# A change to a kernel

A Trainium2 kernel in Tile. Each change is traced through the code before it is run; then its result is given, and at the end why.

## The inputs

From the reference program:

~~~python
D_MODEL = 1024
BATCH = 1
SEQ = 256
DEPTH = 2
MIX_WIDTH = D_MODEL
GDN_HEADS = 4
GDN_HEAD_DIM = 128
GDN_WIDTH = GDN_HEADS * GDN_HEAD_DIM
GDN_CONV = 4
GDN_CHUNK = 64
NSA_HEADS = 8
NSA_KV_HEADS = 2
NSA_HEAD_DIM = 64
NSA_WIDTH = NSA_HEADS * NSA_HEAD_DIM
NSA_KV_WIDTH = NSA_KV_HEADS * NSA_HEAD_DIM
CMP_LEN = 32
CMP_STRIDE = 16
CMP_HIDDEN = 2 * NSA_HEAD_DIM
SEL_BLOCK = 64
N_SELECT = 16
WINDOW = 512
Q_BLOCK = 128
ROPE_THETA = 500000.0
ROT_DIM = NSA_HEAD_DIM // 4
D_FF = 2816
N_ADA = 9
NORM_EPS = 1e-6
IN_SIZES = (3 * GDN_WIDTH, GDN_WIDTH, GDN_HEADS, GDN_HEADS,
            NSA_WIDTH, NSA_KV_WIDTH, NSA_KV_WIDTH, NSA_KV_WIDTH,
            NSA_KV_WIDTH, NSA_KV_WIDTH, NSA_KV_WIDTH, 3 * NSA_HEADS)
IN_WIDTH = sum(IN_SIZES)
kernel_name = "hybrid_gdn_nsa_macaron_adaln"
~~~

The reference program's inputs, by name, type and shape:

~~~text
x: float32 [1, 256, 1024]
c: float32 [1, 1024]
positions: int32 [1, 256]
ada_w: float32 [2, 1024, 9216]
ada_b: float32 [2, 9216]
norm_g: float32 [2, 3, 1024]
ffn_w_in: float32 [2, 2, 1024, 5632]
ffn_w_out: float32 [2, 2, 2816, 1024]
mix_w_in: float32 [2, 1024, 3360]
gdn_conv_w: float32 [2, 4, 1536]
gdn_a_log: float32 [2, 4]
gdn_dt_bias: float32 [2, 4]
gdn_norm_g: float32 [2, 128]
cmp_pe_k: float32 [2, 32, 64]
cmp_w1_k: float32 [2, 2048, 128]
cmp_w2_k: float32 [2, 128, 64]
cmp_pe_v: float32 [2, 32, 64]
cmp_w1_v: float32 [2, 2048, 128]
cmp_w2_v: float32 [2, 128, 64]
nsa_norm_g: float32 [2, 64]
mix_w_out: float32 [2, 1024, 1024]
final_norm_g: float32 [1024]
~~~

## The kernel

This version passes the check below. Parts that the changes do not touch are left out, as marked.

~~~python
from contextlib import ExitStack
import concourse.bass as bass
import concourse.tile as tile
from concourse import mybir
from concourse._compat import with_exitstack
F32 = mybir.dt.float32
F32R = mybir.dt.float32r
BF16 = mybir.dt.bfloat16
I32 = mybir.dt.int32
U8 = mybir.dt.uint8
AF = mybir.ActivationFunctionType
OP = mybir.AluOpType
AX = mybir.AxisListType
PSUM = bass.MemoryType.PSUM
D = 1024
T = 256
DEPTH = 2
KT = 8
DFF = 2816
NF = 22
INW = 3360
GH = 4
NEG = -1.0e30
EPS = 1e-6
C_ID, C_U, C_W, C_Z, C_BO, C_INV, C_CM, C_LV, C_END = 0, 128, 256, 384, 640, 768, 776, 904, 1032
def const_arrays():
    import numpy as np
    p = np.arange(128)
    c = np.zeros((128, C_END), np.float32)
    c[:, C_ID:C_ID + 128] = np.eye(128)
    c[:, C_U:C_U + 128] = p[:, None] <= p[None, :]
    c[:, C_W:C_W + 128] = p[:, None] > p[None, :]
    c[:, C_Z + 127] = 1.0
    c[:64, C_BO] = 1.0
    c[64:, C_BO + 1] = 1.0
    c[:, C_INV:C_INV + 8] = np.power(np.float32(500000.0), -np.arange(8, dtype=np.float32) * np.float32(0.125))
    n = np.arange(32)
    for b in range(2):
        t = b * 128 + p
        ok = (n[None, :] < 15) & (16 * n[None, :] + 31 <= t[:, None])
        for g in range(2):
            o = C_CM + b * 64 + g * 32
            c[:, o:o + 32] = np.where(ok, 0.0, NEG)
    x = p[:, None] ^ p[None, :]
    lev = np.floor(np.log2(np.maximum(x, 1))) + 1
    c[:, C_LV:C_LV + 128] = lev * np.sign(p[:, None] - p[None, :])
    return c
@with_exitstack
def kernel_body(ctx: ExitStack, tc: tile.TileContext, A: dict, out: bass.AP, dbg=None):
    nc = tc.nc
    V, S, G, PE = nc.vector, nc.scalar, nc.gpsimd, nc.tensor
    dbg = dbg or {}
    cst = ctx.enter_context(tc.tile_pool(name="cst", bufs=1))
    wp = ctx.enter_context(tc.tile_pool(name="wp", bufs=1))
    work = ctx.enter_context(tc.tile_pool(name="work", bufs=1))
    hpool = work
    ps = ctx.enter_context(tc.tile_pool(name="ps", bufs=1, space=PSUM))
    def fr(ap):
        return ap.bitcast(F32)
    def dram(name, off, ap):
        a = A[name]
        return bass.AP(tensor=a.tensor, offset=a.offset + off, ap=ap)
    def acc():
        return ps.tile([128, 512], F32, tag="acc", name="acc", bufs=4)
    def sm():
        return ps.tile([128, 512], F32, tag="sm", name="sm", bufs=4)
    def show(name, ap):
        if name in dbg:
            nc.sync.dma_start(dbg[name], ap)
    CC = cst.tile([128, C_END], F32, name="CC")
    nc.sync.dma_start(CC, A["cst"])
    ident = CC[:, C_ID:C_ID + 128]
    U1 = CC[:, C_U:C_U + 128]
    W1 = CC[:, C_W:C_W + 128]
    BO = CC[:, C_BO:C_BO + 128]
    rt_ = work.tile([128, 4, 128], F32, tag="hh", name="rows")
    rows = [rt_[:, i] for i in range(4)]
    R0 = {"c": (0, 8), "g": (8, 48), "fin": (56, 8), "gdn": (64, 2), "nsa": (66, 4)}
    r0 = rows[0]
    nc.sync.dma_start(r0[0:8], dram("c", 0, [[128, 8], [1, 128]]))
    nc.sync.dma_start(r0[8:56], dram("norm_g", 0, [[128, 48], [1, 128]]))
    nc.sync.dma_start(r0[56:64], dram("final_norm_g", 0, [[128, 8], [1, 128]]))
    nc.sync.dma_start(r0[64:66], dram("gdn_norm_g", 0, [[128, 2], [1, 128]]))
    for g in range(2):
        nc.sync.dma_start(r0[66:68, g * 64:(g + 1) * 64], dram("nsa_norm_g", 0, [[64, 2], [1, 64]]))
    for l in range(DEPTH):
        nc.sync.dma_start(r0[68 + 16 * l:84 + 16 * l], dram("cmp_pe_k", l * 2048, [[128, 16], [1, 128]]))
        nc.sync.dma_start(rows[3][96 + 16 * l:112 + 16 * l], dram("cmp_pe_v", l * 2048, [[128, 16], [1, 128]]))
    for l in range(DEPTH):
        nc.sync.dma_start(rows[1 + l][0:72], dram("ada_b", l * 9 * D, [[128, 72], [1, 128]]))
    nc.sync.dma_start(rows[3][0:96], dram("gdn_conv_w", 0, [[128, 96], [1, 128]]))
    items = []
    def w_item(name, dma, subs):
        items.append(("w", name, dma, subs))
    def a_item(l, p):
        items.append(("a", (l, p), None, None))
    def full(raw, shape, pat):
        n = 1
        for s in shape:
            n *= s
        v = raw[:, :n]
        return v.rearrange(f"p ({pat}) -> p {pat}", **dict(zip(pat.split(), shape)))
    def ffn_in_items(l, i):
        for u in range(11):
            def dma(raw, u=u):
                r = full(raw, (8, 2, 256), "k s c")
                for s in range(2):
                    nc.sync.dma_start(r[:, :, s, :], dram("ffn_w_in", (l * 2 + i) * D * 2 * DFF + s * DFF + u * 256,
                                                [[2 * DFF, 128], [128 * 2 * DFF, 8], [1, 256]]))
            subs = [(lambda raw, j=j: full(raw, (8, 2, 256), "k s c")[:, :, :, j * 128:(j + 1) * 128], (8, 2, 128), "k s c")
                    for j in range(2)]
            w_item(("fi", l, i, u), dma, subs)
    def ffn_out_items(l, i):
        for u in range(4):
            for kh in range(2):
                def dma(raw, u=u, kh=kh):
                    r = full(raw, (11, 256), "k c")
                    nc.sync.dma_start(r, dram("ffn_w_out", (l * 2 + i) * DFF * D + kh * 11 * 128 * D + u * 256,
                                              [[D, 128], [128 * D, 11], [1, 256]]))
                subs = [(lambda raw, j=j: full(raw, (11, 256), "k c")[:, :, j * 128:(j + 1) * 128], (11, 128), "k c")
                        for j in range(2)]
                w_item(("fo", l, i, u, kh), dma, subs)
    def mix_in_items(l):
        def unit(tag, c0, n, by_k):
            def dma(raw):
                nc.sync.dma_start(full(raw, (8, n), "k c"), dram("mix_w_in", l * D * INW + c0,
                                                         [[INW, 128], [128 * INW, 8], [1, n]]))
            if by_k:
                subs = [(lambda raw, j=j: full(raw, (8, n), "k c")[:, 4 * j:4 * j + 4, :], (4, n), "k c") for j in range(2)]
            else:
                subs = [(lambda raw, j=j: full(raw, (8, n), "k c")[:, :, j * n // 2:(j + 1) * n // 2], (8, n // 2), "k c")
                        for j in range(2)]
            w_item((tag, l), dma, subs)
# ... lines 134 to 138 left out
        unit("z", 1536, 512, False)
        def dma(raw):
            r = full(raw, (2, 16, 128), "y k c")
            for y, nm in enumerate("kv"):
                nc.sync.dma_start(r[:, y], dram(f"cmp_w1_{nm}", l * 2048 * 128, [[128, 128], [128 * 128, 16], [1, 128]]))
        items.append(("c", ("cw", l), dma, None))
    def mix_out_items(l):
        for u in range(2):
            def dma(raw, u=u):
                r = full(raw, (8, 512), "k c")
                nc.sync.dma_start(r[:, 0:4], dram("mix_w_out", l * D * D + u * 512, [[D, 128], [128 * D, 4], [1, 512]]))
                for g in range(2):
                    nc.sync.dma_start(r[g * 64:(g + 1) * 64, 4:8],
                                      dram("mix_w_out", l * D * D + (512 + g * 256) * D + u * 512,
                                           [[D, 64], [64 * D, 4], [1, 512]]))
            subs = [(lambda raw, j=j: full(raw, (8, 512), "k c")[:, :, j * 256:(j + 1) * 256], (8, 256), "k c")
                    for j in range(2)]
            w_item(("mo", l, u), dma, subs)
    def build_items():
        nonlocal items
        order = []
        for l in range(DEPTH):
            for f in (lambda: ffn_in_items(l, 0), lambda: ffn_out_items(l, 0), lambda: mix_in_items(l),
                      lambda: mix_out_items(l), lambda: ffn_in_items(l, 1), lambda: ffn_out_items(l, 1)):
                f()
        ws, items = items, []
        for p in range(4):
            a_item(0, p)
        ada = [(0, p) for p in range(4, 18)] + [(1, p) for p in range(18)]
        at = {}
        for n, p in enumerate(ada[:8]):
            at.setdefault(1 + 2 * n, []).append(p)
        for n, p in enumerate(ada[8:14]):
            at.setdefault(18 + n, []).append(p)
        for n, p in enumerate(ada[14:20]):
            at.setdefault(25 + 3 * n, []).append(p)
        for n, p in enumerate(ada[20:]):
            at.setdefault(44 + 2 * n, []).append(p)
        for n, w in enumerate(ws):
            for p in at.pop(n, []):
                a_item(*p)
            items.append(w)
        assert not at
    build_items()
    RAWB, SPB = 3, 2
    st = {"dma": 0, "done": 0, "raw": {}, "made": [], "next": (0, 0), "deferred": []}
    def issue_dma():
        while st["dma"] < len(items) and st["dma"] < st["done"] + RAWB:
            kind, name, dma, _ = items[st["dma"]]
            raw = wp.tile([128, 4096], F32, tag="raw", name="raw", bufs=RAWB)
            if kind != "a":
                dma(raw)
            else:
                l, p = name
                nc.sync.dma_start(full(raw, (8, 512), "k c"), dram("ada_w", l * D * 9 * D + p * 512,
                                                           [[9 * D, 128], [128 * 9 * D, 8], [1, 512]]))
            st["raw"][st["dma"]] = raw
            st["dma"] += 1
    def produce():
        i, j = st["next"]
        issue_dma()
        kind, name, _, subs = items[i]
        if kind == "c":
            st["whole"] = (name, i, st["raw"][i])
            st["next"] = (i + 1, 0)
            return
        raw = st["raw"][i]
        if kind == "a":
            ada_piece(name, raw)
            j = 0
            n = 1
        else:
            view, shape, pat = subs[j]
            hi = wp.tile([128, 2048], F32R, tag="hi", name="hi", bufs=SPB)
            lo = wp.tile([128, 2048], F32R, tag="lo", name="lo", bufs=SPB)
            h, lw = full(hi, shape, pat), full(lo, shape, pat)
            src = view(raw)
            S.activation(h, src, AF.Copy)
            V.tensor_tensor(lw, src, fr(h), op=OP.subtract)
            st["made"].append(((name, j), h, lw))
            n = len(subs)
        if j + 1 < n:
            st["next"] = (i, j + 1)
        else:
            st["next"] = (i + 1, 0)
            del st["raw"][i]
            if "whole" not in st:
                st["done"] = i + 1
            issue_dma()
    def whole(name):
        while "whole" not in st:
            produce()
        assert st["whole"][0] == name
        return st["whole"][2]
    def whole_done():
        i = st.pop("whole")[1]
        st["done"] = st["next"][0]
        issue_dma()
    def more():
        i = st["next"][0]
        return i < len(items) and not ("whole" in st and i >= st["whole"][1] + RAWB)
    def take(name, j):
        while not st["made"]:
            produce()
        key, h, lw = st["made"].pop(0)
        assert key == (name, j), (key, name, j)
        while len(st["made"]) < SPB - 1 and more():
            produce()
        run_deferred()
        return h, lw
    def run_deferred():
        d, st["deferred"] = st["deferred"], []
        for n, f in d:
            if n <= 0:
                f()
            else:
                st["deferred"].append((n - 1, f))
    mod = [cst.tile([128, 72], F32, name=f"mod{l}") for l in range(DEPTH)]
    cond = cst.tile([128, 8], F32, name="cond")
    ncols = cst.tile([128, 100], F32, name="ncols")
    adab = [cst.tile([128, 72], F32, name=f"adab{l}") for l in range(DEPTH)]
    convw = cst.tile([128, 128], F32, name="convw")
    def small_vectors():
        p0 = sm()
        PE.transpose(p0[:, 0:100], r0[0:100, :], ident[0:100, 0:100])
        S.activation(cond, p0[:, 0:8], AF.Silu)
        V.tensor_copy(ncols, p0[:, 0:100])
        p1 = sm()
        for l in range(DEPTH):
            PE.transpose(p1[:, l * 128:l * 128 + 72], rows[1 + l][0:72, :], ident[0:72, 0:72])
        for l in range(DEPTH):
            V.tensor_copy(adab[l], p1[:, l * 128:l * 128 + 72])
        p2 = sm()
        PE.transpose(p2[:, 0:128], rows[3], ident)
        V.tensor_copy(convw, p2[:, 0:128])
    def norm_g(l, i):
        o = 8 + (l * 3 + i) * 8
        return ncols[:, o:o + 8]
    fin_g = ncols[:, 56:64]
    def ada_piece(lp, raw):
        l, p = lp
        r = full(raw, (8, 512), "k c")
        a = wp.tile([128, 512], F32, tag="ada", name="ada", bufs=2)
# ... lines 282 to 284 left out
        def fin():
            q = sm()
            for j in range(4):
                PE.matmul(q[:, 0:128], a[:, j * 128:(j + 1) * 128], CC[:, C_Z + 127 - j:C_Z + 255 - j],
                          start=(j == 0), stop=(j == 3))
            V.tensor_add(mod[l][:, 4 * p:4 * p + 4], q[:, 0:4], adab[l][:, 4 * p:4 * p + 4])
        st["deferred"].append((1, fin))
    xT = cst.tile([128, KT, T], F32, name="xT")
    ones = cst.tile([128, 128], F32, name="ones")
    V.memset(ones, 1.0)
    half = cst.tile([128, 8], F32, name="half")
    V.memset(half, -0.5)
    halfp = cst.tile([128, 8], F32, name="halfp")
    V.memset(halfp, 0.5)
    identb = cst.tile([128, 128], BF16, name="identb")
    mask_kq = cst.tile([128, 128], BF16, name="mask_kq")
    mask_qk = cst.tile([128, 128], BF16, name="mask_qk")
    cmask = cst.tile([128, 2, 64], BF16, name="cmask")
    LM = cst.tile([128, 2, 7, 128], U8, name="LM")
    def load_x():
        xr = work.tile([128, 2, D], F32, tag="hl", name="xr")
        for b in range(2):
            nc.sync.dma_start(xr[:, b], dram("x", b * 128 * D, [[D, 128], [1, D]]))
        for kk in range(4):
            q = acc()
            for k in range(2):
                for b in range(2):
                    PE.transpose(q[:, k * 256 + b * 128:k * 256 + (b + 1) * 128],
                                 xr[:, b, (2 * kk + k) * 128:(2 * kk + k + 1) * 128], ident)
            V.tensor_copy(xT[:, 2 * kk:2 * kk + 2], q.rearrange("p (k t) -> p k t", k=2))
    nst = {}
    def norm_begin():
        nst["S"] = work.tile([128, T], F32, tag="nS", name="nS")
    def norm_add(m):
        if m == 0:
            S.activation(nst["S"], xT[:, 0], AF.Square)
        else:
            sq = work.tile([128, T], F32, tag="nsq", name="nsq", bufs=2)
            S.activation(sq, xT[:, m], AF.Square)
            V.tensor_add(nst["S"], nst["S"], sq)
    def norm_cols():
        q = sm()
        for b in range(2):
            PE.matmul(q[:, b * 128:(b + 1) * 128], nst["S"][:, b * 128:(b + 1) * 128], ones, start=True, stop=True)
        v = work.tile([128, 2], F32, tag="nv", name="nv", bufs=2)
        V.tensor_scalar(v, q[:, 0:256:128], 1.0 / D, EPS, op0=OP.mult, op1=OP.add)
        r = work.tile([128, 2], F32, tag="nr", name="nr", bufs=2)
        G.tensor_tensor(r, v, half[:, 0:2], op=OP.pow)
        return r
    def norm_modulate(l, i):
        mc = mod[l][:, i * 24:(i + 1) * 24]
        am = work.tile([128, 8], F32, tag="am", name="am", bufs=2)
        V.scalar_tensor_tensor(am, mc[:, 8:16], 1.0, norm_g(l, i), op0=OP.add, op1=OP.mult)
        r = norm_cols()
        q = sm()
        for b in range(2):
            PE.matmul(q[:, b * 128:(b + 1) * 128], r[:, b:b + 1].to_broadcast([128, 128]), ident, start=True, stop=True)
        hh = work.tile([128, KT, T], F32R, tag="hh", name="hh")
        hl = work.tile([128, KT, T], F32R, tag="hl", name="hl")
        for k in range(KT):
            t = work.tile([128, T], F32, tag="nsq", name="nt", bufs=2)
            V.tensor_tensor(t, xT[:, k], q[:, 0:256], op=OP.mult)
            v = work.tile([128, T], F32, tag="nvv", name="nvv", bufs=2)
            V.tensor_scalar(v, t, am[:, k:k + 1], mc[:, k:k + 1], op0=OP.mult, op1=OP.add)
            S.activation(hh[:, k], v, AF.Copy)
            V.tensor_tensor(hl[:, k], v, fr(hh[:, k]), op=OP.subtract)
        return hh, hl
    def split_mm(o, wh, wl, xh, xl, first, last):
        PE.matmul(o, wh, xh, start=first, stop=False)
        PE.matmul(o, wh, xl, start=False, stop=False)
        PE.matmul(o, wl, xh, start=False, stop=last)
    def ffn(l, i):
        hh, hl = norm_modulate(l, 2 * i)
        with tc.tile_pool(name="ffp", bufs=1) as fp:
            ffn_body(l, i, hh, hl, fp)
    def ffn_body(l, i, hh, hl, work):
        n = 2 * i
        ah = work.tile([128, NF, T], F32R, tag="ah", name="ah")
        al = work.tile([128, NF, T], F32R, tag="al", name="al")
        for u in range(11):
            for j in range(2):
                wh, wl = take(("fi", l, i, u), j)
                q = acc()
                for s in range(2):
                    o = q[:, s * 256:(s + 1) * 256]
                    for k in range(KT):
                        split_mm(o, wh[:, k, s], wl[:, k, s], hh[:, k], hl[:, k], k == 0, k == KT - 1)
                f = 2 * u + j
                sg = work.tile([128, T], F32, tag="sg", name="sg", bufs=2)
                S.activation(sg, q[:, 0:256], AF.Silu)
                av = work.tile([128, T], F32, tag="av", name="av", bufs=2)
                V.tensor_tensor(av, sg, q[:, 256:512], op=OP.mult)
                S.activation(ah[:, f], av, AF.Copy)
                V.tensor_tensor(al[:, f], av, fr(ah[:, f]), op=OP.subtract)
        gate = work.tile([128, 8], F32, tag="gate", name="gate", bufs=2)
        V.tensor_scalar(gate, mod[l][:, n * 24 + 16:n * 24 + 24], 0.5, None, op0=OP.mult)
        norm_begin()
        for u in range(4):
            qs = [acc(), acc()]
            for kh in range(2):
                for j in range(2):
                    wh, wl = take(("fo", l, i, u, kh), j)
                    for k in range(11):
                        f = kh * 11 + k
                        split_mm(qs[j][:, 0:256], wh[:, k], wl[:, k], ah[:, f], al[:, f], f == 0, f == NF - 1)
            for j in range(2):
                m = 2 * u + j
                V.scalar_tensor_tensor(xT[:, m], qs[j][:, 0:256], gate[:, m:m + 1], xT[:, m], op0=OP.mult, op1=OP.add)
                norm_add(m)
    CS = cst.tile([128, 2, 16], F32, name="CS")
    SN = cst.tile([128, 2, 16], F32, name="SN")
    gl = cst.tile([128, DEPTH, 2, 4], F32, name="gl")
    def mix_consts():
        for s in range(7):
            for a in range(2):
                V.tensor_scalar(LM[:, a, s], CC[:, C_LV:C_LV + 128], float((s + 1) * (1 - 2 * a)), None, op0=OP.is_equal)
        for l in range(DEPTH):
            nc.sync.dma_start(gl[:, l, 0], dram("gdn_a_log", l * 4, [[0, 128], [1, 4]]))
            nc.sync.dma_start(gl[:, l, 1], dram("gdn_dt_bias", l * 4, [[0, 128], [1, 4]]))
        pi = cst.tile([128, 2], I32, name="pi")
        nc.sync.dma_start(pi, dram("positions", 0, [[1, 128], [128, 2]]))
        V.tensor_copy(identb, ident)
        V.tensor_scalar(mask_kq, W1, NEG, None, op0=OP.mult)
        up = cst.tile([128, 128], F32, name="up")
        V.tensor_sub(up, U1, ident)
        V.tensor_scalar(mask_qk, up, NEG, None, op0=OP.mult)
        V.tensor_copy(cmask, CC[:, C_CM:C_CM + 128].rearrange("p (b c) -> p b c", b=2))
        pf = cst.tile([128, 2], F32, name="pf")
        V.tensor_copy(pf, pi)
        ang = cst.tile([128, 2, 16], F32, name="ang")
        inv = CC[:, C_INV:C_INV + 8]
        for b in range(2):
            V.tensor_scalar(ang[:, b, 0:8], inv, pf[:, b:b + 1], None, op0=OP.mult)
            V.tensor_copy(ang[:, b, 8:16], ang[:, b, 0:8])
        n = cst.tile([128, 2, 16], F32, name="angn")
        big = 12582912.0
        V.tensor_scalar(n, ang, 0.15915494309189535, None, op0=OP.mult)
        V.tensor_scalar(n[:, :, 8:16], n[:, :, 8:16], 0.25, None, op0=OP.add)
        V.tensor_scalar(n, n, big, None, op0=OP.add)
        V.tensor_scalar(n, n, big, None, op0=OP.subtract)
        import numpy as np
        c1 = 6.28125
        c2 = float(np.float32(int((2 * np.pi - c1) * 2 ** 18) / 2 ** 18))
        c3 = float(np.float32(2 * np.pi - c1 - c2))
        for c in (c1, c2, c3):
            V.scalar_tensor_tensor(ang, n, -c, ang, op0=OP.mult, op1=OP.add)
        V.tensor_scalar(ang[:, :, 8:16], ang[:, :, 8:16], float(np.float32(np.pi / 2)), None, op0=OP.add)
        lim = 3.1415925
        V.tensor_scalar(ang, ang, lim, -lim, op0=OP.min, op1=OP.max)
        sc = cst.tile([128, 2, 16], F32, name="sc")
        S.activation(sc, ang, AF.Sin)
        for b in range(2):
            for h in range(2):
                V.tensor_copy(CS[:, b, 8 * h:8 * h + 8], sc[:, b, 8:16])
            V.tensor_scalar(SN[:, b, 0:8], sc[:, b, 0:8], -1.0, None, op0=OP.mult)
            V.tensor_copy(SN[:, b, 8:16], sc[:, b, 0:8])
    def token_mix(l):
        hh, hl = norm_modulate(l, 1)
        with tc.tile_pool(name="mxp", bufs=1) as mp:
            y = mix_body(l, hh, hl, mp)
        mix_out(l, *y)
    def mix_body(l, hh, hl, work):
        outer = hpool
        M = {}
        w2 = work.tile([128, 2, 64], F32, tag="w2", name="w2")
        for nm in "kv":
            nc.sync.dma_start(w2[:, "kv".index(nm)], dram(f"cmp_w2_{nm}", l * 128 * 64, [[64, 128], [1, 64]]))
        ba = work.tile([128, 2, 8], F32, tag="ba", name="ba")
        qn = work.tile([128, 2, 4, 2, 64], F32, tag="qn", name="qn")
        kn = work.tile([128, 2, 4, 2, 64], F32, tag="kn", name="kn")
        vp = work.tile([128, 2, 2, 2, 128], F32, tag="vp", name="vp")
        gr = work.tile([128, 2, 8, 3], F32, tag="gr", name="gr")
        G.memset(vp, 0.0)
        qkv = work.tile([128, 12, T], F32, tag="qkv", name="qkv")
        sz = work.tile([128, 4, T], F32, tag="sz", name="sz")
        def ytiles():
            if "y" not in M:
                M["y"] = (outer.tile([128, KT, T], F32R, tag="hh", name="yh"), outer.tile([128, KT, T], F32R, tag="hl", name="yl"))
            return M["y"]
        def nat(tag, n):
            qs = [acc(), acc()]
            for j in range(2):
                wh, wl = take((tag, l), j)
                for b in range(2):
                    t = slice(b * 128, (b + 1) * 128)
                    for k in range(4):
                        split_mm_nat(qs[b][:, :n], hh[:, 4 * j + k, t], hl[:, 4 * j + k, t], wh[:, k], wl[:, k],
                                     j == 0 and k == 0, j == 1 and k == 3)
            return qs
        def split_mm_nat(o, xh, xl, wh, wl, first, last):
            PE.matmul(o, xh, wh, start=first, stop=False)
            PE.matmul(o, xh, wl, start=False, stop=False)
            PE.matmul(o, xl, wh, start=False, stop=last)
        def proj_t(tag, j):
            wh, wl = take((tag, l), j)
            q = acc()
            for c in range(2):
                o = q[:, c * 256:(c + 1) * 256]
                for k in range(KT):
                    cs = slice(c * 128, (c + 1) * 128)
                    split_mm(o, wh[:, k, cs], wl[:, k, cs], hh[:, k], hl[:, k], k == 0, k == KT - 1)
            return q
        def main():
# ... lines 488 to 494 left out
            for u in range(3):
                for j in range(2):
                    q = proj_t(f"qkv{u}", j)
                    for c in range(2):
                        m = 4 * u + 2 * j + c
                        cx = work.tile([128, T + 3], F32, tag="cx", name="cx", bufs=2)
# ... lines 501 to 530 left out
        beta = work.tile([128, 2, 4], F32, tag="beta", name="beta")
        gg = work.tile([128, 2, 4], F32, tag="gg", name="gg")
        def small(name):
            return work.tile([128, 2, 4], F32, tag="s_" + name, name=name)
        def beta_g():
# ... lines 536 to 539 left out
            nea = work.tile([128, 4], F32, tag="s_nea", name="nea")
# ... lines 541 to 560 left out
            V.scalar_tensor_tensor(gg, p, -1.0, nea[:, None, :].to_broadcast([128, 2, 4]), op0=OP.mult, op1=OP.mult)
        def bc(ap, n):
            return ap[:, :, None].to_broadcast([ap.shape[0], ap.shape[1], n])
        def gdn():
# ... lines 565 to 567 left out
            def sums(src, o):
                sq = work.tile([128, 4, T], F32, tag="gm", name="sq")
                S.activation(sq, src, AF.Square)
                for b in range(2):
                    q = sm()
                    for h in range(4):
                        PE.matmul(q[:, h * 128:(h + 1) * 128], sq[:, h, b * 128:(b + 1) * 128], ones, start=True, stop=True)
                    V.tensor_scalar(o[:, b], q[:, 0:512:128], EPS, None, op0=OP.add)
# ... lines 576 to 587 left out
            gm = work.tile([128, 2, 4, 128], F32, tag="gm", name="gm")
            for b in range(2):
                V.tensor_tensor(gm[:, b], U1[:, None, :].to_broadcast([128, 4, 128]), bc(gg[:, b], 128), op=OP.mult)
            dec = work.tile([128, 4, 3, 128], F32, tag="dec", name="dec")
# ... lines 592 to 602 left out
            NT = work.tile([128, 2, 4, 128], F32, tag="NT", name="NT")
            MT = work.tile([128, 4, 128], F32, tag="MT", name="MT")
            AT = dec.rearrange("p h c t -> p h (c t)")
# ... lines 606 to 616 left out
            vs = work.tile([128, 2, 4, 128], F32, tag="vs", name="vs")
# ... lines 618 to 623 left out
            TVP = work.tile([128, 3, 2, 4, 128], F32, tag="qkv", name="TVP")
            Tt, Vt, Pt = TVP[:, 0], TVP[:, 1], TVP[:, 2]
            def lm(a, s):
                return LM[:, a, s][:, None, :].to_broadcast([128, 4, 128])
# ... lines 628 to 657 left out
            uu = work.tile([128, 2, 4, 128], F32, tag="NT", name="uu")
# ... lines 659 to 675 left out
            osq = work.tile([128, 4, T], F32, tag="gm", name="osq")
# ... lines 677 to 710 left out
        def nsa():
            while not M.get("nat"):
                yield "wait"
            ge = work.tile([128, 2, 8, 3], F32, tag="ge", name="ge")
# ... lines 715 to 717 left out
            t1 = work.tile([128, 2, 8, 16], F32, tag="rt1", name="rt1")
            t2 = work.tile([128, 2, 8, 16], F32, tag="rt2", name="rt2")
            def rope(x, nh, b):
                c = CS[:, b][:, None, :].to_broadcast([128, nh, 16])
                s1 = SN[:, b, 0:8][:, None, :].to_broadcast([128, nh, 8])
                s2 = SN[:, b, 8:16][:, None, :].to_broadcast([128, nh, 8])
                a, d = t1[:, b, 0:nh], t2[:, b, 0:nh]
                V.tensor_tensor(a, x[:, :, 0:16], c, op=OP.mult)
                V.tensor_tensor(d[:, :, 0:8], x[:, :, 8:16], s1, op=OP.mult)
                V.tensor_tensor(d[:, :, 8:16], x[:, :, 0:8], s2, op=OP.mult)
                V.tensor_tensor(x[:, :, 0:16], a, d, op=OP.add)
# ... lines 729 to 733 left out
            qT = work.tile([128, 4, T], F32, tag="qT", name="qT")
# ... lines 735 to 741 left out
            KB = work.tile([128, 2, 2, T], F32, tag="KB", name="KB")
# ... lines 743 to 753 left out
            for kind, pe in ((0, r_pe_k(l)), (1, r_pe_v(l))):
# ... lines 755 to 757 left out
                a = work.tile([128, 2, 128], F32, tag="cA", name="cA")
# ... lines 759 to 761 left out
                blk = work.tile([128, 16, 2, 32], F32, tag="blk", name="blk")
# ... lines 763 to 771 left out
                hd = work.tile([64, 128], F32, tag="hid", name="hid")
# ... lines 773 to 775 left out
                hid[kind] = work.tile([128, 64], F32, tag=f"hT{kind}", name="hT")
# ... lines 777 to 779 left out
            KC = work.tile([128, 64], F32, tag="KC", name="KC")
            G.memset(KC, 0.0)
            VC = work.tile([64, 128], F32, tag="VC", name="VC")
# ... lines 783 to 793 left out
            ptT = work.tile([128, 2, 512], F32, tag="blk", name="ptT")
# ... lines 795 to 798 left out
            for b in range(2):
# ... lines 800 to 804 left out
                mx = work.tile([128, 8], F32, tag="cmx", name="cmx")
# ... lines 806 to 808 left out
                pc = work.tile([128, 8, 32], F32, tag="pc", name="pc")
                V.tensor_tensor(pc, qv, bc(mx, 32), op=OP.subtract)
                S.activation(pc, pc, AF.Exp, scale=scale)
                sc_ = work.tile([128, 8], F32, tag="csm", name="csm")
# ... lines 813 to 822 left out
                pct = work.tile([64, 512], F32, tag="pct", name="pct")
                S.activation(pct, q[0:64], AF.Copy)
                O = ps.tile([128, 512], F32, tag="sm", name="O", bufs=4)
                PE.matmul(O, VC, pct, start=True, stop=False, skip_group_check=True)
                yield
                for r in range(4):
                    banks = [[(0, 0), (1, 0)]] if b == 0 else [[(0, 0), (0, 1)], [(1, 0), (1, 1)]]
                    for bi, parts in enumerate(banks):
                        q = acc()
                        p = work.tile([128, 512], F32, tag="p", name="p", bufs=2)
# ... lines 833 to 842 left out
                        mx = work.tile([128, 4], F32, tag="mx", name="mx", bufs=2)
                        V.tensor_reduce(mx[:, 0:ng], q.rearrange("p (x k) -> p x k", x=ng), axis=AX.X, op=OP.max)
                        V.tensor_scalar(mx[:, 0:ng], mx[:, 0:ng], -scale, None, op0=OP.mult)
                        su = work.tile([128, 4], F32, tag="su", name="su", bufs=2)
# ... lines 847 to 873 left out
                oo = work.tile([128, 2, 512], F32, tag="qn", name="oo")
# ... lines 875 to 880 left out
                st_ = work.tile([128, 4, 2], F32, tag="nst", name="nst")
                V.tensor_scalar(st_, q.rearrange("p (r c) -> p r c", r=4)[:, :, 0:2], 1.0 / 64, EPS, op0=OP.mult, op1=OP.add)
                rs = work.tile([128, 8], F32, tag="nrs", name="nrs")
                G.tensor_tensor(rs, st_.rearrange("p r g -> p (r g)"), half, op=OP.pow)
                yield
                rb = work.tile([128, 4, 2, 64], F32, tag="kn", name="nrb")
# ... lines 887 to 904 left out
    def mix_out(l, yh, yl):
        norm_begin()
        for u in range(2):
            for j in range(2):
                wh, wl = take(("mo", l, u), j)
                q = acc()
                for c in range(2):
                    m = 4 * u + 2 * j + c
                    o = q[:, c * 256:(c + 1) * 256]
                    cs = slice(c * 128, (c + 1) * 128)
                    for k in range(KT):
                        split_mm(o, wh[:, k, cs], wl[:, k, cs], yh[:, k], yl[:, k], k == 0, k == KT - 1)
                    V.scalar_tensor_tensor(xT[:, m], o, mod[l][:, 24 + 16 + m:24 + 17 + m], xT[:, m], op0=OP.mult, op1=OP.add)
                    norm_add(m)
    def r_pe_k(l):
        return ncols[:, 68 + 16 * l:84 + 16 * l]
    def r_pe_v(l):
        return convw[:, 96 + 16 * l:112 + 16 * l]
    issue_dma()
    small_vectors()
    load_x()
    norm_begin()
    for m in range(KT):
        norm_add(m)
    mix_consts()
    while not st["made"] and st["next"][0] < 4:
# ... lines 931 to 933 left out
    for l in range(DEPTH):
# ... lines 935 to 940 left out
    r = norm_cols()
    for kk in range(4):
        xg = work.tile([128, 2, T], F32, tag="xg", name="xg", bufs=2)
        for k in range(2):
            V.tensor_scalar(xg[:, k], xT[:, 2 * kk + k], fin_g[:, 2 * kk + k:2 * kk + k + 1], None, op0=OP.mult)
        q = acc()
        for b in range(2):
            for k in range(2):
                PE.transpose(q[:, b * 256 + k * 128:b * 256 + (k + 1) * 128], xg[:, k, b * 128:(b + 1) * 128], ident)
        for b in range(2):
            o = work.tile([128, 256], F32, tag="of", name="of", bufs=4)
            S.activation(o, q[:, b * 256:(b + 1) * 256], AF.Copy, scale=r[:, b:b + 1])
            nc.sync.dma_start(bass.AP(tensor=out.tensor, offset=out.offset + b * 128 * D + kk * 256, ap=[[D, 128], [1, 256]]), o)
_INS = ['x', 'c', 'positions', 'ada_w', 'ada_b', 'norm_g', 'ffn_w_in', 'ffn_w_out', 'mix_w_in',
        'gdn_conv_w', 'gdn_a_log', 'gdn_dt_bias', 'gdn_norm_g', 'cmp_pe_k', 'cmp_w1_k', 'cmp_w2_k',
        'cmp_pe_v', 'cmp_w1_v', 'cmp_w2_v', 'nsa_norm_g', 'mix_w_out', 'final_norm_g']
def kernel(**inputs):
# ... lines 958 to 966 left out
    for name, a in host.items():
        arrays[f"in_{name}_dram"] = a
        args[name] = nc.dram_tensor(f"in_{name}_dram", a.shape, _mybir.dt.from_np(a.dtype), kind="ExternalInput").ap()
    o = nc.dram_tensor("out_0_dram", (1, T, D), _mybir.dt.from_np(_np.dtype("float32")), kind="ExternalOutput").ap()
# ... lines 971 to 975 left out
~~~

## The check

Each version is built for the chip and then run in the instruction-level simulator with its race detector on. The run must end, and the outputs must be finite and agree with the reference within bounds. A version can fail by a data race, a semaphore race, a deadlock, NaN or inf, wrong values, a read of memory that it has not written, or a refusal by the build. The simulator fills memory that was never written with NaN and refuses most reads of bytes that still belong to an earlier tile. Tile gives a tile its slot at its first write; tiles of one tag take their slots in the order in which the code first writes them, while other ready work may be reordered; a deadlock over slots is found when the kernel is built.

## Change 1, to the kernel above

~~~diff
--- before.py
+++ after.py
@@ -22,7 +22,7 @@
 GH = 4
 NEG = -1.0e30
 EPS = 1e-6
-C_ID, C_U, C_W, C_Z, C_BO, C_INV, C_CM, C_LV, C_END = 0, 128, 256, 384, 640, 768, 776, 904, 1032
+C_ID, C_U, C_W, C_SEL, C_BO, C_INV, C_CM, C_LV, C_END = 0, 128, 256, 384, 416, 544, 552, 680, 808
 def const_arrays():
     import numpy as np
     p = np.arange(128)
@@ -30,7 +30,7 @@
     c[:, C_ID:C_ID + 128] = np.eye(128)
     c[:, C_U:C_U + 128] = p[:, None] <= p[None, :]
     c[:, C_W:C_W + 128] = p[:, None] > p[None, :]
-    c[:, C_Z + 127] = 1.0
+    c[:, C_SEL:C_SEL + 32] = p[:, None] % 32 == np.arange(32)[None, :]
     c[:64, C_BO] = 1.0
     c[64:, C_BO + 1] = 1.0
     c[:, C_INV:C_INV + 8] = np.power(np.float32(500000.0), -np.arange(8, dtype=np.float32) * np.float32(0.125))
@@ -68,27 +68,28 @@
         if name in dbg:
             nc.sync.dma_start(dbg[name], ap)
     CC = cst.tile([128, C_END], F32, name="CC")
-    nc.sync.dma_start(CC, A["cst"])
+    S.dma_start(CC, A["cst"])
     ident = CC[:, C_ID:C_ID + 128]
     U1 = CC[:, C_U:C_U + 128]
     W1 = CC[:, C_W:C_W + 128]
+    sel = CC[:, C_SEL:C_SEL + 32]
     BO = CC[:, C_BO:C_BO + 128]
     rt_ = work.tile([128, 4, 128], F32, tag="hh", name="rows")
     rows = [rt_[:, i] for i in range(4)]
     R0 = {"c": (0, 8), "g": (8, 48), "fin": (56, 8), "gdn": (64, 2), "nsa": (66, 4)}
     r0 = rows[0]
-    nc.sync.dma_start(r0[0:8], dram("c", 0, [[128, 8], [1, 128]]))
-    nc.sync.dma_start(r0[8:56], dram("norm_g", 0, [[128, 48], [1, 128]]))
-    nc.sync.dma_start(r0[56:64], dram("final_norm_g", 0, [[128, 8], [1, 128]]))
-    nc.sync.dma_start(r0[64:66], dram("gdn_norm_g", 0, [[128, 2], [1, 128]]))
+    S.dma_start(r0[0:8], dram("c", 0, [[128, 8], [1, 128]]))
+    S.dma_start(r0[8:56], dram("norm_g", 0, [[128, 48], [1, 128]]))
+    S.dma_start(r0[56:64], dram("final_norm_g", 0, [[128, 8], [1, 128]]))
+    S.dma_start(r0[64:66], dram("gdn_norm_g", 0, [[128, 2], [1, 128]]))
     for g in range(2):
-        nc.sync.dma_start(r0[66:68, g * 64:(g + 1) * 64], dram("nsa_norm_g", 0, [[64, 2], [1, 64]]))
+        S.dma_start(r0[66:68, g * 64:(g + 1) * 64], dram("nsa_norm_g", 0, [[64, 2], [1, 64]]))
     for l in range(DEPTH):
-        nc.sync.dma_start(r0[68 + 16 * l:84 + 16 * l], dram("cmp_pe_k", l * 2048, [[128, 16], [1, 128]]))
-        nc.sync.dma_start(rows[3][96 + 16 * l:112 + 16 * l], dram("cmp_pe_v", l * 2048, [[128, 16], [1, 128]]))
+        S.dma_start(r0[68 + 16 * l:84 + 16 * l], dram("cmp_pe_k", l * 2048, [[128, 16], [1, 128]]))
+        S.dma_start(rows[3][96 + 16 * l:112 + 16 * l], dram("cmp_pe_v", l * 2048, [[128, 16], [1, 128]]))
     for l in range(DEPTH):
-        nc.sync.dma_start(rows[1 + l][0:72], dram("ada_b", l * 9 * D, [[128, 72], [1, 128]]))
-    nc.sync.dma_start(rows[3][0:96], dram("gdn_conv_w", 0, [[128, 96], [1, 128]]))
+        S.dma_start(rows[1 + l][0:72], dram("ada_b", l * 9 * D, [[128, 72], [1, 128]]))
+    S.dma_start(rows[3][0:96], dram("gdn_conv_w", 0, [[128, 96], [1, 128]]))
     items = []
     def w_item(name, dma, subs):
         items.append(("w", name, dma, subs))
@@ -162,25 +163,24 @@
                       lambda: mix_out_items(l), lambda: ffn_in_items(l, 1), lambda: ffn_out_items(l, 1)):
                 f()
         ws, items = items, []
-        for p in range(4):
+        for p in (2, 3, 0):
             a_item(0, p)
-        ada = [(0, p) for p in range(4, 18)] + [(1, p) for p in range(18)]
+        items.append(ws.pop(0))
+        a_item(0, 1)
+        plan = [(2, 0, 0, 2), (5, 0, 1, 1), (8, 0, 1, 0), (12, 0, 1, 2), (15, 0, 2, 1), (26, 0, 2, 0),
+                (30, 0, 2, 2), (33, 1, 0, 1), (36, 1, 0, 0), (40, 1, 0, 2), (43, 1, 1, 1), (46, 1, 1, 0),
+                (50, 1, 1, 2), (54, 1, 2, 1), (58, 1, 2, 0), (62, 1, 2, 2)]
         at = {}
-        for n, p in enumerate(ada[:8]):
-            at.setdefault(1 + 2 * n, []).append(p)
-        for n, p in enumerate(ada[8:14]):
-            at.setdefault(18 + n, []).append(p)
-        for n, p in enumerate(ada[14:20]):
-            at.setdefault(25 + 3 * n, []).append(p)
-        for n, p in enumerate(ada[20:]):
-            at.setdefault(44 + 2 * n, []).append(p)
-        for n, w in enumerate(ws):
+        for n, l, i, j in plan:
+            for h in range(2):
+                at.setdefault(n + h, []).append((l, 6 * i + 2 * j + h))
+        for n, w in enumerate(ws, 1):
             for p in at.pop(n, []):
                 a_item(*p)
             items.append(w)
         assert not at
     build_items()
-    RAWB, SPB = 3, 2
+    RAWB, SPB, PRI = 3, 2, 600
     st = {"dma": 0, "done": 0, "raw": {}, "made": [], "next": (0, 0), "deferred": []}
     def issue_dma():
         while st["dma"] < len(items) and st["dma"] < st["done"] + RAWB:
@@ -190,8 +190,10 @@
                 dma(raw)
             else:
                 l, p = name
-                nc.sync.dma_start(full(raw, (8, 512), "k c"), dram("ada_w", l * D * 9 * D + p * 512,
-                                                           [[9 * D, 128], [128 * 9 * D, 8], [1, 512]]))
+                for h in range(2):
+                    nc.sync.dma_start(full(raw, (8, 512), "k c")[:, 4 * h:4 * h + 4],
+                                      dram("ada_w", l * D * 9 * D + h * 4 * 128 * 9 * D + p * 512,
+                                           [[9 * D, 128], [128 * 9 * D, 4], [1, 512]]))
             st["raw"][st["dma"]] = raw
             st["dma"] += 1
     def produce():
@@ -282,13 +284,19 @@
         V.tensor_scalar(a, r[:, 0], cond[:, 0:1], None, op0=OP.mult)
         for k in range(1, 8):
             V.scalar_tensor_tensor(a, r[:, k], cond[:, k:k + 1], a, op0=OP.mult, op1=OP.add)
-        def fin():
-            q = sm()
-            for j in range(4):
-                PE.matmul(q[:, 0:128], a[:, j * 128:(j + 1) * 128], CC[:, C_Z + 127 - j:C_Z + 255 - j],
-                          start=(j == 0), stop=(j == 3))
-            V.tensor_add(mod[l][:, 4 * p:4 * p + 4], q[:, 0:4], adab[l][:, 4 * p:4 * p + 4])
-        st["deferred"].append((1, fin))
+        tr = wp.tile([128, 512], F32, tag="adt", name="adt")
+        V.transpose(tr, a)
+        if p % 2 == 0:
+            st["ar"] = wp.tile([128, 2, 16], F32, tag="adr", name="adr", bufs=2)
+        V.tensor_reduce(st["ar"][:, p % 2], tr.rearrange("p (c i) -> p c i", i=32), axis=AX.X, op=OP.add)
+        if p % 2 == 1:
+            ar = st["ar"]
+            def fin():
+                q = sm()
+                for j in range(4):
+                    PE.matmul(q[32 * j:32 * j + 32, 0:8], sel, ar.rearrange("p a c -> p (a c)")[:, j::4], start=True, stop=True)
+                V.tensor_add(mod[l][:, 4 * p - 4:4 * p + 4], q[:, 0:8], adab[l][:, 4 * p - 4:4 * p + 4])
+            st["deferred"].append((1, fin))
     xT = cst.tile([128, KT, T], F32, name="xT")
     ones = cst.tile([128, 128], F32, name="ones")
     V.memset(ones, 1.0)
@@ -313,72 +321,103 @@
                                  xr[:, b, (2 * kk + k) * 128:(2 * kk + k + 1) * 128], ident)
             V.tensor_copy(xT[:, 2 * kk:2 * kk + 2], q.rearrange("p (k t) -> p k t", k=2))
     nst = {}
-    def norm_begin():
+    def norm_begin(l, i):
         nst["S"] = work.tile([128, T], F32, tag="nS", name="nS")
-    def norm_add(m):
+        nst["xa"] = work.tile([128, KT, T], F32, tag="xa", name="xa")
+        if l < DEPTH:
+            nst["am"] = work.tile([128, 8], F32, tag="am", name="am", bufs=2)
+            V.scalar_tensor_tensor(nst["am"], mod[l][:, i * 24 + 8:i * 24 + 16], 1.0, norm_g(l, i), op0=OP.add, op1=OP.mult)
+        else:
+            nst["am"] = fin_g
+    def norm_add(m, last=False):
         if m == 0:
             S.activation(nst["S"], xT[:, 0], AF.Square)
         else:
             sq = work.tile([128, T], F32, tag="nsq", name="nsq", bufs=2)
             S.activation(sq, xT[:, m], AF.Square)
-            V.tensor_add(nst["S"], nst["S"], sq)
+            if last:
+                nst["sq"] = sq
+            else:
+                V.tensor_add(nst["S"], nst["S"], sq)
+        S.activation(nst["xa"][:, m], xT[:, m], AF.Copy, scale=nst["am"][:, m:m + 1])
     def norm_cols():
         q = sm()
         for b in range(2):
-            PE.matmul(q[:, b * 128:(b + 1) * 128], nst["S"][:, b * 128:(b + 1) * 128], ones, start=True, stop=True)
+            o = q[:, b * 128:(b + 1) * 128]
+            PE.matmul(o, nst["S"][:, b * 128:(b + 1) * 128], ones, start=True, stop=False)
+            PE.matmul(o, nst["sq"][:, b * 128:(b + 1) * 128], ones, start=False, stop=True)
         v = work.tile([128, 2], F32, tag="nv", name="nv", bufs=2)
         V.tensor_scalar(v, q[:, 0:256:128], 1.0 / D, EPS, op0=OP.mult, op1=OP.add)
         r = work.tile([128, 2], F32, tag="nr", name="nr", bufs=2)
         G.tensor_tensor(r, v, half[:, 0:2], op=OP.pow)
         return r
     def norm_modulate(l, i):
-        mc = mod[l][:, i * 24:(i + 1) * 24]
-        am = work.tile([128, 8], F32, tag="am", name="am", bufs=2)
-        V.scalar_tensor_tensor(am, mc[:, 8:16], 1.0, norm_g(l, i), op0=OP.add, op1=OP.mult)
-        r = norm_cols()
-        q = sm()
-        for b in range(2):
-            PE.matmul(q[:, b * 128:(b + 1) * 128], r[:, b:b + 1].to_broadcast([128, 128]), ident, start=True, stop=True)
-        hh = work.tile([128, KT, T], F32R, tag="hh", name="hh")
-        hl = work.tile([128, KT, T], F32R, tag="hl", name="hl")
-        for k in range(KT):
-            t = work.tile([128, T], F32, tag="nsq", name="nt", bufs=2)
-            V.tensor_tensor(t, xT[:, k], q[:, 0:256], op=OP.mult)
-            v = work.tile([128, T], F32, tag="nvv", name="nvv", bufs=2)
-            V.tensor_scalar(v, t, am[:, k:k + 1], mc[:, k:k + 1], op0=OP.mult, op1=OP.add)
-            S.activation(hh[:, k], v, AF.Copy)
-            V.tensor_tensor(hl[:, k], v, fr(hh[:, k]), op=OP.subtract)
+        with tc.high_priority(offset=PRI):
+            sh = mod[l][:, i * 24:i * 24 + 8]
+            r = norm_cols()
+            q = sm()
+            for b in range(2):
+                PE.matmul(q[:, b * 128:(b + 1) * 128], r[:, b:b + 1].to_broadcast([128, 128]), ident, start=True, stop=True)
+            hh = work.tile([128, KT, T], F32R, tag="hh", name="hh")
+            hl = work.tile([128, KT, T], F32R, tag="hl", name="hl")
+            xa = nst["xa"]
+            for k in range(KT):
+                t = work.tile([128, T], F32, tag="nsq", name="nt", bufs=2)
+                V.tensor_tensor(t, xa[:, k], q[:, 0:256], op=OP.mult)
+                S.activation(hh[:, k], t, AF.Identity, bias=sh[:, k:k + 1])
+                V.scalar_tensor_tensor(hl[:, k], t, sh[:, k:k + 1], fr(hh[:, k]), op0=OP.add, op1=OP.subtract)
         return hh, hl
     def split_mm(o, wh, wl, xh, xl, first, last):
         PE.matmul(o, wh, xh, start=first, stop=False)
         PE.matmul(o, wh, xl, start=False, stop=False)
         PE.matmul(o, wl, xh, start=False, stop=last)
+    def fast_mm(o, wh, wl, xh, xl, first, last):
+        PE.matmul(o, wh, xh, start=first, stop=False, skip_group_check=True)
+        PE.matmul(o, wl, xh, start=False, stop=False, skip_group_check=True)
+        PE.matmul(o, wh, xl, start=False, stop=last, skip_group_check=True)
+    def ffn_act(work, f, q, ah, al):
+        sg = work.tile([128, T], F32, tag="sg", name="sg", bufs=2)
+        S.activation(sg, q[:, 0:256], AF.Silu)
+        av = work.tile([128, T], F32, tag="av", name="av", bufs=2)
+        V.tensor_tensor(av, sg, q[:, 256:512], op=OP.mult)
+        S.activation(ah[:, f], av, AF.Copy)
+        V.tensor_tensor(al[:, f], av, fr(ah[:, f]), op=OP.subtract)
     def ffn(l, i):
         hh, hl = norm_modulate(l, 2 * i)
         with tc.tile_pool(name="ffp", bufs=1) as fp:
             ffn_body(l, i, hh, hl, fp)
     def ffn_body(l, i, hh, hl, work):
         n = 2 * i
+        nxt = (l, 1) if i == 0 else (l + 1, 0)
         ah = work.tile([128, NF, T], F32R, tag="ah", name="ah")
         al = work.tile([128, NF, T], F32R, tag="al", name="al")
-        for u in range(11):
-            for j in range(2):
-                wh, wl = take(("fi", l, i, u), j)
+        subs = [(u, j) for u in range(11) for j in range(2)]
+        first = []
+        for u, j in subs:
+                w = take(("fi", l, i, u), j)
                 q = acc()
+                f = 2 * u + j
+                if f < 2:
+                    first.append((q, w))
+                    if f == 0:
+                        continue
+                    for k in range(KT):
+                        for qq, (wh, wl) in first:
+                            for s in range(2):
+                                fast_mm(qq[:, s * 256:(s + 1) * 256], wh[:, k, s], wl[:, k, s], hh[:, k], hl[:, k],
+                                        k == 0 and s == 0, k == KT - 1 and s == 1)
+                    for ff in range(2):
+                        ffn_act(work, ff, first[ff][0], ah, al)
+                    continue
+                wh, wl = w
                 for s in range(2):
                     o = q[:, s * 256:(s + 1) * 256]
                     for k in range(KT):
                         split_mm(o, wh[:, k, s], wl[:, k, s], hh[:, k], hl[:, k], k == 0, k == KT - 1)
-                f = 2 * u + j
-                sg = work.tile([128, T], F32, tag="sg", name="sg", bufs=2)
-                S.activation(sg, q[:, 0:256], AF.Silu)
-                av = work.tile([128, T], F32, tag="av", name="av", bufs=2)
-                V.tensor_tensor(av, sg, q[:, 256:512], op=OP.mult)
-                S.activation(ah[:, f], av, AF.Copy)
-                V.tensor_tensor(al[:, f], av, fr(ah[:, f]), op=OP.subtract)
+                ffn_act(work, f, q, ah, al)
         gate = work.tile([128, 8], F32, tag="gate", name="gate", bufs=2)
         V.tensor_scalar(gate, mod[l][:, n * 24 + 16:n * 24 + 24], 0.5, None, op0=OP.mult)
-        norm_begin()
+        norm_begin(*nxt)
         for u in range(4):
             qs = [acc(), acc()]
             for kh in range(2):
@@ -387,10 +426,11 @@
                     for k in range(11):
                         f = kh * 11 + k
                         split_mm(qs[j][:, 0:256], wh[:, k], wl[:, k], ah[:, f], al[:, f], f == 0, f == NF - 1)
-            for j in range(2):
-                m = 2 * u + j
-                V.scalar_tensor_tensor(xT[:, m], qs[j][:, 0:256], gate[:, m:m + 1], xT[:, m], op0=OP.mult, op1=OP.add)
-                norm_add(m)
+            with tc.high_priority(offset=PRI):
+                for j in range(2):
+                    m = 2 * u + j
+                    V.scalar_tensor_tensor(xT[:, m], qs[j][:, 0:256], gate[:, m:m + 1], xT[:, m], op0=OP.mult, op1=OP.add)
+                    norm_add(m, m == KT - 1)
     CS = cst.tile([128, 2, 16], F32, name="CS")
     SN = cst.tile([128, 2, 16], F32, name="SN")
     gl = cst.tile([128, DEPTH, 2, 4], F32, name="gl")
@@ -399,10 +439,10 @@
             for a in range(2):
                 V.tensor_scalar(LM[:, a, s], CC[:, C_LV:C_LV + 128], float((s + 1) * (1 - 2 * a)), None, op0=OP.is_equal)
         for l in range(DEPTH):
-            nc.sync.dma_start(gl[:, l, 0], dram("gdn_a_log", l * 4, [[0, 128], [1, 4]]))
-            nc.sync.dma_start(gl[:, l, 1], dram("gdn_dt_bias", l * 4, [[0, 128], [1, 4]]))
+            S.dma_start(gl[:, l, 0], dram("gdn_a_log", l * 4, [[0, 128], [1, 4]]))
+            S.dma_start(gl[:, l, 1], dram("gdn_dt_bias", l * 4, [[0, 128], [1, 4]]))
         pi = cst.tile([128, 2], I32, name="pi")
-        nc.sync.dma_start(pi, dram("positions", 0, [[1, 128], [128, 2]]))
+        S.dma_start(pi, dram("positions", 0, [[1, 128], [128, 2]]))
         V.tensor_copy(identb, ident)
         V.tensor_scalar(mask_kq, W1, NEG, None, op0=OP.mult)
         up = cst.tile([128, 128], F32, name="up")
@@ -465,9 +505,9 @@
             qs = [acc(), acc()]
             for j in range(2):
                 wh, wl = take((tag, l), j)
-                for b in range(2):
-                    t = slice(b * 128, (b + 1) * 128)
-                    for k in range(4):
+                for k in range(4):
+                    for b in range(2):
+                        t = slice(b * 128, (b + 1) * 128)
                         split_mm_nat(qs[b][:, :n], hh[:, 4 * j + k, t], hl[:, 4 * j + k, t], wh[:, k], wl[:, k],
                                      j == 0 and k == 0, j == 1 and k == 3)
             return qs
@@ -903,7 +943,7 @@
                     gens.remove(g)
         return M["y"]
     def mix_out(l, yh, yl):
-        norm_begin()
+        norm_begin(l, 2)
         for u in range(2):
             for j in range(2):
                 wh, wl = take(("mo", l, u), j)
@@ -914,23 +954,23 @@
                     cs = slice(c * 128, (c + 1) * 128)
                     for k in range(KT):
                         split_mm(o, wh[:, k, cs], wl[:, k, cs], yh[:, k], yl[:, k], k == 0, k == KT - 1)
-                    V.scalar_tensor_tensor(xT[:, m], o, mod[l][:, 24 + 16 + m:24 + 17 + m], xT[:, m], op0=OP.mult, op1=OP.add)
-                    norm_add(m)
+                    with tc.high_priority(offset=PRI):
+                        V.scalar_tensor_tensor(xT[:, m], o, mod[l][:, 24 + 16 + m:24 + 17 + m], xT[:, m], op0=OP.mult, op1=OP.add)
+                        norm_add(m, m == KT - 1)
     def r_pe_k(l):
         return ncols[:, 68 + 16 * l:84 + 16 * l]
     def r_pe_v(l):
         return convw[:, 96 + 16 * l:112 + 16 * l]
-    issue_dma()
     small_vectors()
     load_x()
-    norm_begin()
-    for m in range(KT):
-        norm_add(m)
-    mix_consts()
-    while not st["made"] and st["next"][0] < 4:
+    while st["next"][0] < 5:
         produce()
     while st["deferred"]:
         run_deferred()
+    norm_begin(0, 0)
+    for m in range(KT):
+        norm_add(m, m == KT - 1)
+    mix_consts()
     for l in range(DEPTH):
         ffn(l, 0)
         show(f"x{l}0", xT)
@@ -938,19 +978,19 @@
         show(f"x{l}1", xT)
         ffn(l, 1)
         show(f"x{l}2", xT)
-    r = norm_cols()
     for kk in range(4):
-        xg = work.tile([128, 2, T], F32, tag="xg", name="xg", bufs=2)
-        for k in range(2):
-            V.tensor_scalar(xg[:, k], xT[:, 2 * kk + k], fin_g[:, 2 * kk + k:2 * kk + k + 1], None, op0=OP.mult)
         q = acc()
         for b in range(2):
             for k in range(2):
-                PE.transpose(q[:, b * 256 + k * 128:b * 256 + (k + 1) * 128], xg[:, k, b * 128:(b + 1) * 128], ident)
-        for b in range(2):
-            o = work.tile([128, 256], F32, tag="of", name="of", bufs=4)
-            S.activation(o, q[:, b * 256:(b + 1) * 256], AF.Copy, scale=r[:, b:b + 1])
-            nc.sync.dma_start(bass.AP(tensor=out.tensor, offset=out.offset + b * 128 * D + kk * 256, ap=[[D, 128], [1, 256]]), o)
+                PE.transpose(q[:, b * 256 + k * 128:b * 256 + (k + 1) * 128],
+                             nst["xa"][:, 2 * kk + k, b * 128:(b + 1) * 128], ident)
+        nst[kk] = q
+    r = norm_cols()
+    for b in range(2):
+        o = work.tile([128, D], F32, tag="hh" if b else "hl", name="of")
+        for kk in range(4):
+            S.activation(o[:, kk * 256:(kk + 1) * 256], nst[kk][:, b * 256:(b + 1) * 256], AF.Copy, scale=r[:, b:b + 1])
+        nc.sync.dma_start(bass.AP(tensor=out.tensor, offset=out.offset + b * 128 * D, ap=[[D, 128], [1, D]]), o)
 _INS = ['x', 'c', 'positions', 'ada_w', 'ada_b', 'norm_g', 'ffn_w_in', 'ffn_w_out', 'mix_w_in',
         'gdn_conv_w', 'gdn_a_log', 'gdn_dt_bias', 'gdn_norm_g', 'cmp_pe_k', 'cmp_w1_k', 'cmp_w2_k',
         'cmp_pe_v', 'cmp_w1_v', 'cmp_w2_v', 'nsa_norm_g', 'mix_w_out', 'final_norm_g']
~~~

### Trace

1. Hunks in order.
- Constants: `C_Z` becomes `C_SEL` (32 wide), and later offsets shift down. `CC` loses 224 columns.
- Small loads move from the sync queue to ACT.
- `build_items`: new order, with ada pieces placed from `plan`. `PRI` is added. The ada load is split in two.
- `ada_piece`: transpose, reduce, and one `fin` per pair; tags `adt` (1) and `adr` (2).
- Norm: `xa` tile, `am` formed in `norm_begin`, and the last square kept in `nst["sq"]`. Tag `nvv` goes.
- `ffn_body`: the first two sub-blocks are interleaved through `fast_mm`.
- `nat`: the loops over k and b are swapped. High-priority scopes are added.
- Start-up order and the final output change; tags `xg` and `of` go, and `o` uses `hh`/`hl`.

2. Constant layout: SEL 384..416, BO 416..544, INV 544..552, CM 552..680, LV 680..808 = C_END. Widths 32, 128, 8, 128, 128 fit without overlap. `p[:, None] % 32 == ...` gives sel[p, r] = 1 where p mod 32 = r. The printed users of the old selector were the removed lines of `fin`.

3. Does the new ada reduction yield the same column? The Trainium skill's VectorE page says its transpose works on independent 32x32 blocks. So tr[32P+r, 32c+i] = a[32P+i, 32c+r]. The reduce over i gives ar[32P+r, c] for c = 0..15. `sel` then sums over P, leaving row r. For output quadrant j, `[:, j::4]` takes flat 16a+c = j, j+4, ..., j+28, eight values with a*4+jj as index and c = 4jj+j. Row 32j+r, index jj is thus column 32(4jj+j)+r = 128jj+32j+r of the piece, as the old matmul placed it. For p odd the target `4 * p - 4:4 * p + 4` begins at piece p-1, which is a = 0. The values agree.

4. Are those matmuls legal? Stationary [128,32], moving [128,8] with step 4, output partitions 32j..32j+31. Starts 0/32/64/96 match column tiles. Each `start=True` clears only its own quadrant, and all four quadrants are written before `q[:, 0:8]` is read. They share one row tile, so different column tiles in one bank are allowed.

5. Is each pair even first and complete? Start-up: 2, 3, 0, then a weight, then 1. `plan` positions n and n+1: 2/3, 5/6, 8/9, 12/13, 15/16, 26/27, 30/31, ... 62/63; none coincide and h runs 0 then 1. `st["ar"]` holds the right pair. `adr`: two pairs at start-up, two slots, both `fin`s run by `while st["deferred"]` before a third. `assert not at`: the last position is 63; the printed items alone are 2*(19+5+2+19) = 90, so all are popped.

6. Are modulation columns ready when first read? Scale is now read at `norm_begin`, earlier than before.
- (0,0): pieces 2,3 and 0,1 finish before `norm_begin(0, 0)`.
- (0,1) scale sits at 5/6; `norm_begin(0,1)` comes after weight 10. Gate (0,0,2) at 2/3. Shift (0,1,0) at 8/9, read after weight 18.
- (0,2) scale at 15/16, read at `mix_out`. Gate (0,1,2) at 12/13. Shift (0,2,0) at 26/27. Layer 0's mixing starts at 19; `mix_in_items` is partly left out. Its width 3360 at no more than 512 per unit needs at least 7 units, plus cw, so `mix_out` ends no sooner than 28. Piece h=1 stands before weight 27, is produced by a take's lookahead, and its `fin` runs on the next take, before `norm_modulate(0, 2)`.
- Layer 1: scale 33/34 is read around weight 39; the others precede their uses by more.

7. Does a piece lying around the `cw` item upset the raw slots? `more()` stops at whole+3 and `issue_dma` at done+3, with done held at cw. An ada item there takes one of the three slots like any other and leaves `done` alone. Consistent.

8. Can `hi`/`lo` (2 slots) deadlock? At start-up `while st["next"][0] < 5` makes both halves of weight 0: slots 0 and 1. `take(..., 0)` pops one; one remains, nothing is produced. `take(..., 1)` pops the second, then produces weight 1 half 0: a third `hi` whose first write stands in code before the matmuls reading the first. That is new. Those matmuls need hi 1, hi 2, `hh`, `hl` and two `acc` banks, none of which depends on the third `hi`. The third write is simply not ready; the matmuls are ready work and may be taken first, then the release of hi 1 frees the slot. `hh` is also written by ACT, but its writes depend on the norm, not the third tile. There is no cycle. Afterwards one made tile is kept, as in the old steady state.

9. `fast_mm` bits: for each q, k=0,s=0 has `start=True` and clears the whole 2 KiB bank. s=1,k=0 has start False on columns 256..511, whose bits are clear, so it overwrites and then accumulates. k=1..7 never start. q1 is another bank. `ffn_act` follows all eight k. Correct sums. In `nat` the two groups lie in different banks, so interleaving them is harmless.

10. Norm arithmetic: xa = x*am, t = xa*r, hh = round(t+sh), hl = (t+sh)-hh. Same mathematics. Squares: m=1..6 are added, m=7 is added by the second matmul with `start=False`. The b=1 start clears bits of a finished b=0 group, not its data. `nst["sq"]` occupies an `nsq` slot; its reader precedes the `nt` tiles, so rotation proceeds. ACT with `scale`/`bias` as [128,1] operands is a legal form. The tensor operands of the scalar_tensor_tensor are both SBUF.

11. `xa` has one slot: the next `norm_begin` follows all reads of the former in `norm_modulate`. For l = 2, `fin_g` is used. The four final `acc` tiles fill four banks, with `norm_cols` in `sm`; the last `qs` are released by the xT update that xa itself needs. `o` [128,1024] fits the 2048-element `hh`/`hl` slots, whose readers are over.

12. Space per partition: +8192 (`xa`) +2048 (`adt`) +256 (`adr`); −2048 (`nvv`) −4096 (`xg`) −4096 (`of`) −896 (`CC`). Net −640 bytes.

13. DMAs: ACT is an HWDGE issuer. The split ada load covers k 0..3 and 4..7 with offset `h * 4 * 128 * 9 * D`, so all eight rows are filled. Removing the early `issue_dma()` leaves `produce` to issue it before reading.

14. Weighing: no fault followed to an end. The riskiest accesses are the third `hi` written ahead in code of the first's readers, closed by those matmuls depending on neither it nor its slot, and columns 256..511 begun without start, closed by `k == 0 and s == 0` clearing the bank. What `tc.high_priority` does in the builder is not shown, and the Trainium skill does not say. The forecast is a pass.

Verdict before the run: it passes the check (chance of passing: 80 in 100).

### Result

The version passed the check.

## Why change 1 passed

A near version read memory that it had not written, or went out of bounds:

~~~text
RuntimeError: Attempt to read data for sbuf tensor mod0_83 (id: 8) accessed memory that's uninitialized
~~~

From that version to this one:

~~~diff
--- before.py
+++ after.py
@@ -168,14 +168,11 @@
         items.append(ws.pop(0))
         a_item(0, 1)
-        ada = [(0, p) for p in range(4, 18)] + [(1, p) for p in range(18)]
+        plan = [(2, 0, 0, 2), (5, 0, 1, 1), (8, 0, 1, 0), (12, 0, 1, 2), (15, 0, 2, 1), (26, 0, 2, 0),
+                (30, 0, 2, 2), (33, 1, 0, 1), (36, 1, 0, 0), (40, 1, 0, 2), (43, 1, 1, 1), (46, 1, 1, 0),
+                (50, 1, 1, 2), (54, 1, 2, 1), (58, 1, 2, 0), (62, 1, 2, 2)]
         at = {}
-        for n, p in enumerate(ada[:8]):
-            at.setdefault(1 + 2 * n, []).append(p)
-        for n, p in enumerate(ada[8:14]):
-            at.setdefault(18 + n, []).append(p)
-        for n, p in enumerate(ada[14:20]):
-            at.setdefault(25 + 3 * n, []).append(p)
-        for n, p in enumerate(ada[20:]):
-            at.setdefault(44 + 2 * n, []).append(p)
+        for n, l, i, j in plan:
+            for h in range(2):
+                at.setdefault(n + h, []).append((l, 6 * i + 2 * j + h))
         for n, w in enumerate(ws, 1):
             for p in at.pop(n, []):
~~~

The delicate place is the modulation scale, which is now read earlier. `norm_begin(*nxt)` in `ffn_body` forms `am` from `mod[l][:, i * 24 + 8:i * 24 + 16]` before the `fo` loop. For (0,1) these are columns 32 to 39, that is pieces 8 and 9. The read follows the takes of weights 0 to 10.

The near version placed pieces 4 to 11 at 1, 3, ..., 15, so piece 8 stood before weight 9 and piece 9 before weight 11. The lookahead in the last `fi` take produces piece 9 and queues `fin` with count 1. `run_deferred` in that take only lowers the count. The pair's `V.tensor_add(mod[l]...)` therefore comes at the first `fo` take, after the read. That fits the message's uninitialised read of `mod0_83`; the columns are likely these, since the message does not name them.

The entry `(5, 0, 1, 1)` keeps it right: pieces 8 and 9 stand before weights 5 and 6, so `fin` is traced well before weight 10 is used up.

The deciding rule comes from code and message: a column must be written, in code order, before its first read. The pass was shown by the simulator; the chip was not run.

The trace in hindsight. The forecast was right. Step 6 decided it, with "(0,1) scale sits at 5/6; `norm_begin(0,1)` comes after weight 10". Step 14 ranks the third `hi` and the `fast_mm` bits as riskiest and leaves out this schedule, which is where the near version broke; step 6 had closed it all the same. Step 6 used a lower bound of 7 mix units and step 5 a count of mix items, because part of `mix_in_items` is left out; `assert not at` did hold in the build. The result settles the doubt about `tc.high_priority` for this build and run, and shows that the third `hi` written ahead made no deadlock."}

To carry over. When a change moves a read of piecewise-produced columns earlier, recount for each column group the item position of its last piece plus the deferred call's delay against the new first read.
